# A change to a kernel

A Trainium2 kernel in raw Bass. Each change is traced through the code before it is run; then its result is given, and at the end why.

## The inputs

From the reference program:

~~~python
D_MODEL = 1024
BATCH = 1
SEQ = 256
DEPTH = 4
DEC_BATCH = 8
DEC_SEQ = 4
PAST_LEN = 256
PAGE_SIZE = 128
N_MIXERS = 3
N_A = (DEPTH + 2) // 3
N_B = (DEPTH + 1) // 3
N_C = DEPTH // 3
D_FF = 2816
NORM_EPS = 1e-6
RWKV_HEAD_DIM = 64
RWKV_HEADS = D_MODEL // RWKV_HEAD_DIM
RWKV_DECAY_LORA = 64
RWKV_AAA_LORA = 64
RWKV_MV_LORA = 32
RWKV_GATE_LORA = 160
RWKV_LNX_EPS = 64e-5
DIFF_HEADS = 8
DIFF_HEAD_DIM = 64
DIFF_E = 2 * DIFF_HEAD_DIM
DIFF_WIDTH = DIFF_HEADS * DIFF_E
SUBLN_EPS = 1e-5
Q_BLOCK = 128
REL_BUCKETS = 32
REL_MAX_EXACT = 16
REL_MAX_DIST = 128
GDN_HEADS = 8
GDN_DK = 128
GDN_DV = 128
GDN_CONV = 4
GDN_CHUNK = 64
GDN_QKV = GDN_HEADS * (2 * GDN_DK + GDN_DV)
GDN_IN = GDN_QKV + GDN_HEADS * GDN_DV + 2 * GDN_HEADS
kernel_name = 'hybrid_rwkv7_diffattn_gdn_macaron_step'
~~~

The reference program's inputs, by name, type and shape:

~~~text
x_prompt: float32 [1, 256, 1024]
x_sample: float32 [8, 4, 1024]
state_rwkv_wkv: float32 [2, 8, 16, 64, 64]
state_rwkv_shift: float32 [2, 8, 1024]
cache_attn_k: float32 [1, 20, 128, 8, 128]
cache_attn_v: float32 [1, 20, 128, 8, 128]
state_gdn: float32 [1, 8, 8, 128, 128]
state_gdn_conv: float32 [1, 8, 3, 3072]
page_table: int32 [8, 2]
norm_w: float32 [4, 3, 1024]
final_norm_w: float32 [1024]
ffn_w_gate: float32 [4, 2, 1024, 2816]
ffn_w_up: float32 [4, 2, 1024, 2816]
ffn_w_down: float32 [4, 2, 2816, 1024]
rwkv_mu: float32 [2, 6, 1024]
rwkv_w_rkv: float32 [2, 3, 1024, 1024]
rwkv_w_o: float32 [2, 1024, 1024]
rwkv_w0: float32 [2, 1024]
rwkv_w1: float32 [2, 1024, 64]
rwkv_w2: float32 [2, 64, 1024]
rwkv_a0: float32 [2, 1024]
rwkv_a1: float32 [2, 1024, 64]
rwkv_a2: float32 [2, 64, 1024]
rwkv_g1: float32 [2, 1024, 160]
rwkv_g2: float32 [2, 160, 1024]
rwkv_k_k: float32 [2, 1024]
rwkv_k_a: float32 [2, 1024]
rwkv_r_k: float32 [2, 16, 64]
rwkv_lnx_w: float32 [2, 1024]
rwkv_lnx_b: float32 [2, 1024]
rwkv_v0: float32 [1, 1024]
rwkv_v1: float32 [1, 1024, 32]
rwkv_v2: float32 [1, 32, 1024]
attn_w_qkv: float32 [1, 1024, 3072]
attn_w_o: float32 [1, 1024, 1024]
attn_lambda: float32 [1, 4, 64]
attn_subln_w: float32 [1, 128]
rel_bias: float32 [32, 8]
gdn_w_in: float32 [1, 1024, 4112]
gdn_conv_w: float32 [1, 4, 3072]
gdn_a_log: float32 [1, 8]
gdn_dt_bias: float32 [1, 8]
gdn_norm_w: float32 [1, 128]
gdn_w_o: float32 [1, 1024, 1024]
~~~

## The kernel

This version passes the check below. Parts that the changes do not touch are left out, as marked.

~~~python
import math
import numpy as np
import concourse.bass as bass
from concourse import mybir
from contextlib import ExitStack
D = 1024
SEQ = 256
DEC_B, DEC_T = 8, 4
NS = DEC_B * DEC_T
NT = SEQ + NS
CH = D // 128
DFF = 2816
FCH = DFF // 128
DEPTH = 4
EPS = 1e-6
SLOTS = 4
GU_UNITS = FCH // 2
DN_UNITS = 8
FFN_UNITS = GU_UNITS + DN_UNITS
PIECES = 2 * FFN_UNITS
PARTS = CH + FCH
# ... lines 22 to 29 left out
def constant_table():
    m = np.arange(128)[:, None]
    n = np.arange(128)[None, :]
    parts, at = {}, 0
    cols = []
    def put(name, a):
        nonlocal at
        a = np.asarray(a, np.float32)
        full = np.zeros((128, a.shape[1]), np.float32)
        full[:a.shape[0]] = a
        cols.append(full)
        parts[name] = (at, at + a.shape[1])
        at += a.shape[1]
# ... lines 43 to 80 left out
AH = 8
PAST = 256
PAGE = 128
BUCKETS = 32
NEG = -1e30
FAR = PAST + DEC_T - 1
FN = FAR + 1 + 128
SK = PAST + NS
LAM_INIT = 0.8 - 0.6 * math.exp(-0.3)
# ... lines 90 to 94 left out
def attention_constants():
    parts, cols, at = {}, [], 0
    def put(name, a):
        nonlocal at
        full = np.zeros((128, a.shape[1]), np.float32)
        full[:a.shape[0]] = a
        cols.append(full)
        parts[name] = (at, at + a.shape[1])
        at += a.shape[1]
# ... lines 104 to 107 left out
    for i in range(DEC_T):
# ... lines 109 to 111 left out
        one = np.zeros((BUCKETS + 1, SK))
        one[np.where(dist >= 0, bucket_of(np.maximum(dist, 0)), BUCKETS), key] = 1
# ... lines 114 to 120 stand in the diff
    f32 = mybir.dt.float32
    ALU = mybir.AluOpType
    ACT = mybir.ActivationFunctionType
    AX = mybir.AxisListType
    ctx = ExitStack()
    with ctx:
        def sb(name, shape, dt=f32):
# ... lines 128 to 136 left out
        wflat = work[:, :, :, :].rearrange("p a c n -> p (a c n)")
        silu = wflat[:, 2 * FCH * NT:(2 * FCH + 2) * NT].rearrange("p (f n) -> p f n", n=NT)
        prod = wflat[:, (2 * FCH + 2) * NT:(2 * FCH + 4) * NT].rearrange("p (f n) -> p f n", n=NT)
        def part(name, at, shape):
            return nc.alloc_sbuf_tensor_at(name, [128] + shape, mybir.dt.float32r, offset=work_at + 4 * at)
# ... lines 142 to 146 left out
        h_hi = part("h_hi", w_at + 8192, [CH, NT])
        h_lo = part("h_lo", w_at + 8192 + CH * NT, [CH, NT])
# ... lines 149 to 155 left out
        rinv = sb("rinv", [128, NT])
# ... lines 157 to 160 left out
        ident = const("ident")
        ones = const("ones")
        eps_col = sb("eps_col", [128, 4])
        prm = sb("prm", [128, 512])
        banks = ctx.enter_context(nc.psum_tensor("banks", [128, 8, 512], f32))
        bank = [banks[:, i] for i in range(8)]
# ... lines 167 to 176 left out
        half_done = sem("half_done")
        slot_full = [sem(f"slot{i}_full") for i in range(SLOTS)]
# ... lines 179 to 182 left out
        act_hi_ready = sem("act_hi_ready")
        act_lo_ready = sem("act_lo_ready")
        x_updated = sem("x_updated")
        squared = sem("squared")
        ssq_done = sem("ssq_done")
        rms_done = sem("rms_done")
        rinv_done = sem("rinv_done")
        h_ready = sem("h_ready")
# ... lines 191 to 198 left out
        NORM = vec(t["norm_w"].rearrange("l j (c q) -> (l j c) q", q=128), 96)
# ... lines 200 to 210 left out
        SUBLN = vec(t["attn_subln_w"], 1)
# ... lines 212 to 215 left out
        unit_base = {}
# ... lines 217 to 234 left out
        for s, (kind, n) in enumerate(stages):
# ... lines 236 to 251 left out
        def HD(unit, halves):
            return 2 * SLOTS + sum(u[1] for u in units[0:max(unit, 0)]) + 2 * min(unit, 0) + halves
# ... lines 254 to 257 left out
        def full(unit):
            return 16 * sum(len(u[0]) for u in units[unit % SLOTS:unit + 1:SLOTS])
        def split_credit(s):
            return 2 * SLOTS + PIECES * ffn_before[s]
        def W(i):
            return work[:, i]
# ... lines 264 to 275 left out
        hflat = h[:, :, :].rearrange("p c n -> p (c n)")
# ... lines 277 to 290 left out
        seqBK = [XTfin, Yc, scr[:, 2560:3072].rearrange("p (c n) -> p c n", n=64)] + [spare(RT_, 64 * i) for i in range(1, 4)]
        seqS = work[:, K_:V_ + 1, :, 0:256].rearrange("p a c n -> p (a c) n")
# ... lines 293 to 300 stand in the diff
        omka = hflat[:, 2272:2280]
# ... lines 302 to 329 left out
        proj_evac = sem("proj_evac")
# ... lines 331 to 374 left out
        split_hi = sem("split_hi")
        split_lo = sem("split_lo")
# ... lines 377 to 388 left out
        invy_raw = sem("invy_raw")
# ... lines 390 to 397 stand in the diff
            owner = max(s for s in unit_base if unit_base[s] <= N)
            k = 2 * CH if N - unit_base[owner] < GU_UNITS else FCH // 2
            return ring[:, N % SLOTS, 0:256 * k].rearrange("p (k c) -> p k c", c=256)[:, :, 128 * e:128 * e + 128], k
        OPEN = 3
        def reversed_queries(qt):
            return slice(127, None, -1) if qt == 0 else slice(255, 127, -1)
# ... lines 404 to 414 stand in the diff
                seen[s_] = seen.get(s_, 0) + n
                eng.wait_ge(s_, seen[s_])
# ... lines 417 to 421 left out
        for s, (kind, n) in enumerate(stages):
            proj_before[s] = sum(PRODUCTS[k](i) for k, i in stages[:s])
# ... lines 424 to 448 stand in the diff
        acol = sb("acol", [128, 32])
        neg_max, expsum, rcp, coef = (acol[:, 4 * i:4 * i + 4] for i in range(4))
        lam_col, sub_col = acol[:, 16:17], acol[:, 17:18]
# ... lines 452 to 457 stand in the diff
        attn_in = sem("attn_in")
        lam_sums = cs_ready
        lam_exp = p_prev_ready
        rel_const = sem("rel_const")
# ... lines 462 to 467 left out
        rel_rows_ready = last_cols_ready
# ... lines 469 to 482 left out
        page_in = [sem(f"page_in{i}") for i in range(4)]
# ... lines 484 to 492 left out
        s_summed = sprob_ready
# ... lines 494 to 540 left out
        BETA, G_, EGC, NEGC, EDL, EGL, BEDL, NBETA = range(8)
# ... lines 542 to 625 left out
        at = 0
# ... lines 627 to 638 left out
        def _(sp):
# ... lines 640 to 691 left out
        def _(pe):
# ... lines 693 to 710 left out
            def norm(k, at=0):
                pe.wait_ge(presummed, len(PRESUM) * (k + 1))
                for c in (5, 6, 7):
                    pe.wait_ge(squared, 8 * k + c + 1)
                    last = nc.tensor.matmul(bank[at][:, 0:NT], ones[:, :], h[:, c, :], start=(c == 5), stop=(c == 7))
                last.then_inc(ssq_done, 1)
            def three_products(out, w_hi_k, w_lo_k, x_hi_k, x_lo_k, start, stop):
                nc.tensor.matmul(out, w_hi_k, x_hi_k, start=start, stop=False)
                nc.tensor.matmul(out, w_lo_k, x_hi_k, start=False, stop=False)
                return nc.tensor.matmul(out, w_hi_k, x_lo_k, start=False, stop=stop)
# ... lines 721 to 735 left out
            def unit_in(N):
                pe.wait_ge(slot_full[N % SLOTS], full(N))
            def square(N, src, d0, banks_free):
                for d in range(8):
                    if d % 4 == 0:
                        unit_in(N + d // 4)
                    banks_free(d)
                    w = ring[:, (N + d // 4) % SLOTS, :].rearrange("p (k n) -> p k n", n=512)
                    for k in range(CH):
                        last = nc.tensor.matmul(bank[(d0 + d) % 8][:, 0:NT], w[:, k, 128 * (d % 4):128 * (d % 4) + 128],
                                                src[:, k, :], start=(k == 0), stop=(k == CH - 1))
                    last.then_inc(half_done, 1)
# ... lines 748 to 1101 left out
                                                    skip_group_check=True)
                last.then_inc(seq_new_raw, 1)
# ... lines 1104 to 1112 stand in the diff
                after(rel_rows_ready)
                for a in range(2):
# ... lines 1115 to 1119 left out
                def page_transposes(u):
                    b_, a = divmod(u, 2)
                    if a == 0:
                        after(page_in[b_ % 4], 32)
                    for q in range(4):
# ... lines 1125 to 1131 stand in the diff
                    after(pageT_ready_act)
                    after(pageT_ready_dve)
# ... lines 1134 to 1139 left out
                def four_sequences(u0):
# ... lines 1141 to 1145 left out
                            after(sbias_ready, 2)
                        last = page_scores(u)
# ... lines 1148 to 1155 stand in the diff
                        nc.tensor.matmul(bank[6 + sub][32 * (hd % 4):32 * (hd % 4) + 32, NS * (hd // 4):NS * (hd // 4) + NS],
                                         W(Q_)[HALVES[sub], hd, SEQ:], W(1)[HALVES[sub], hd, SEQ:], start=True, stop=True)
# ... lines 1158 to 1177 left out
                def scores(n):
                    hd, qt = jobs[n]
# ... lines 1180 to 1190 left out
                def values(n):
                    hd, qt = jobs[n]
# ... lines 1193 to 1199 left out
                def page_values(b_):
                    if b_ % 4 == 0:
                        after(diff_apart_ready)
                    after(page_in[b_ % 4], 32)
                    for g in range(2):
# ... lines 1205 to 1211 stand in the diff
                            last = nc.tensor.matmul(bank[7][32 * (hd % 4):32 * (hd % 4) + 32, 128 * (hd // 4):128 * (hd // 4) + 128],
                                                    diffT_new[:, 32 * hd:32 * hd + 32], aval[0:NS, 2, 128 * hd:128 * hd + 128],
# ... lines 1214 to 1235 left out
                split_square(s, b + 6)
                after(og_ready, 5)
# ... lines 1238 to 1244 stand in the diff
                                               conv_rows[:, 128 * c:128 * c + 128], ident[0:24, 0:24])
                last.then_inc(prev_raw, 1)
# ... lines 1247 to 1557 left out
            def gdn_turn(c):
                after(got_ready)
                for hp in range(4):
# ... lines 1561 to 1570 stand in the diff
                    attention(s)
                if kind == "gdn":
                    gdn(s)
# ... lines 1574 to 1580 stand in the diff
                    with pe.Fori(0, 2) as i:
                        for j in range(4):
                            half = j % 2
                            for dc in range(2):
                                if half == 0:
                                    pe.wait_ge(x_updated, i * 4 + (8 * (s + 1) - 4 + 2 * (j // 2) + dc + 1))
                                pe.wait_ge(w_lo_ready, i * 8 + (w0 + FCH + 2 * j + dc + 1))
                                for k in range(11):
                                    if k == 0 and dc == 0 and j < 2:
                                        pe.wait_ge(act_lo_ready, parts + CH + 11 * (half + 1))
                                    last = three_products(bank[4 + 2 * (j // 2) + dc][:, 0:NT], w_hi[dc][:, k, :], w_lo[dc][:, k, :],
                                                          hid_hi[:, 11 * half + k, :], hid_lo[:, 11 * half + k, :],
                                                          half == 0 and k == 0, half == 1 and k == 10)
# ... lines 1594 to 1600 stand in the diff
                    last = nc.tensor.transpose(bank[4 + c % 2 ][0:tn, 128 * i:128 * i + 128],
                                               h[:, c, t0:t0 + tn], ident[:, :])
                last.then_inc(y_transposed, 1)
        @block.scalar
        def _(act):
# ... lines 1606 to 1608 left out
            def norm(k):
                for c in (6, 7):
                    square_x(k, c)
                root(k, 0)
            def root(k, at):
# ... lines 1614 to 1620 stand in the diff
            def first_pieces(k):
                high_part(unit_base[k], 0)
# ... lines 1623 to 1628 left out
            def out_w_high(s, N, d):
                bufs = out_w_hi[stages[s][0]]
                if d % 4 == 0:
                    act.wait_ge(slot_full[(N + d // 4) % SLOTS], full(N + d // 4))
# ... lines 1633 to 1658 left out
            def rwkv(s, j):
# ... lines 1660 to 1751 left out
            def chunk_rhs(g):
                after(chunk_r_raw)
                nc.scalar.copy(RU[:, 4 * g:4 * g + 4, :].rearrange("p c n -> p (c n)"), bank[RU_BANK[g]][:, 0:256]).then_inc(chunk_r_ready, 1)
            def chunk_solve(g):
                after(chunk_u_raw)
                nc.scalar.copy(RU[:, 4 * g:4 * g + 4, :].rearrange("p c n -> p (c n)"), bank[RU_BANK[g]][:, 256:512]).then_inc(chunk_u_ready, 1)
            def sample_transposed(b):
                after(seq_t_raw)
                nc.scalar.copy(seqT[b][:, 0:4].rearrange("p c b n -> p (c b n)"), bank[0 if b % 2 else 1][:, :]).then_inc(seq_t_ready_act, 1)
# ... lines 1761 to 1791 stand in the diff
                    for e in range(2):
                        last = nc.scalar.copy(akey[0:tn, i, 512 * e:512 * e + 512], bank[e][0:tn, :])
# ... lines 1794 to 1832 left out
            def gdn(s):
# ... lines 1834 to 1937 left out
            def sample_copy(a):
                after(sread_raw)
                nc.scalar.copy(sRead[:, :, a, :], bank[a][:, 0:256].rearrange("p (w n) -> p w n", w=2)).then_inc(sread_ready, 1)
            def queried(c):
                after(go1_raw)
                for hp in range(4):
                    last = nc.scalar.activation(gcO[:, hp, :], bank[5][:, 128 * hp:128 * hp + 128], ACT.Copy,
                                                scale=per_chunk(EGC)[:, c, hp:hp + 1])
                last.then_inc(go1_ready, 1)
            def turned(c):
                after(goT_raw)
                nc.scalar.copy(W(GO_)[:, :, RC * c:RC * c + RC].rearrange("p (h e) t -> p h e t", e=2),
                               bank[5][:, :].rearrange("p (h e t) -> p h e t", h=4, e=2)).then_inc(goT_ready, 1)
            for s, (kind, n) in enumerate(stages):
                m, b = ffn_before[s], unit_base[s]
                if kind != "ffn":
                    norm(s)
                if kind == "attn":
                    attention(s)
                if kind == "gdn":
                    gdn(s)
                if kind == "rwkv":
                    rwkv(s, n)
                if kind == "ffn":
# ... lines 1962 to 1964 left out
                    for u in range(GU_UNITS):
                        for e in range(2):
                            f = FCH * m + 2 * u + e
                            act.wait_ge(half_done, HD(b + u, e + 1))
# ... lines 1969 to 1972 left out
                            nc.scalar.copy(hid_hi[:, 2 * u + e, :], prod[:, e, :]).then_inc(act_hi_ready, 1)
                    for u in range(GU_UNITS, FFN_UNITS):
                        v = u - GU_UNITS
                        for e in range(2):
                            c = v // 2 * 2 + e
                            if u < FFN_UNITS - 1 or leads_to_ffn(s):
                                act.wait_ge(half_done, HD(b + u, e + 1))
                                if c == CH - 1 and v % 2:
# ... lines 1981 to 1987 stand in the diff
            norm(len(stages))
        @block.vector
        def _(dve):
            dve.wait_ge(prm_transposed, 1)
            nc.vector.tensor_copy(prm[:, 0:N_NORM], bank[0][:, 0:N_NORM]).then_inc(prm_ready, 1)
# ... lines 1993 to 1996 left out
            def inverse_rms(k):
                dve.wait_ge(rms_done, k + 1)
                nc.vector.reciprocal(rinv[:, :], rms[:, :]).then_inc(rinv_done, 1)
                dve.wait_ge(rinv_done, k + 1)
            def norm(k, g):
                inverse_rms(k)
                for c in range(CH):
# ... lines 2004 to 2011 stand in the diff
                raw, k = weight_piece(N, e)
                owner = max(s for s in unit_base if unit_base[s] <= N)
                dve.wait_ge(w_hi_ready, PIECES * ffn_before[owner] + 2 * (N - unit_base[owner]) + e + 1)
                nc.vector.tensor_tensor(w_lo[e][:, 0:k, :], raw, w_hi[e][:, 0:k, :], ALU.subtract).then_inc(w_lo_ready, 1)
            after = follow(dve)
            steps = [0]
            def link(ins):
                steps[0] += 1
                ins.then_inc(dve_step, 1)
                dve.wait_ge(dve_step, steps[0])
            V = nc.vector
            TT = nc.vector.tensor_tensor
            def rwkv(s, j):
# ... lines 2025 to 2034 left out
                def with_inverse(i):
                    t, n, _ = own_part(i)
                    inverse = bank[SPREAD_BANK[i]][:, 0:CH * n].rearrange("p (c n) -> p c n", n=n)
                    after(rk_sum, 3 if i == 0 else 1)
                    TT(W(AT_)[:, :, t], W(AT_)[:, :, t], inverse, ALU.mult)
# ... lines 2040 to 2046 stand in the diff
                for i in range(1, DEC_T):
                    TT(xs[:, :, :, i], us[:, :, :, i - 1], us[:, :, :, i], ALU.subtract)
                link(TT(xs[:, :, :, 0], shift_cols[:, :, :], us[:, :, :, 0], ALU.subtract))
                for i, m in enumerate((1, 4, 5, 3, 0, 2)):
                    if i == 5:
                        dve.wait_ge(proj_evac, base + n_products(j) - 24)
# ... lines 2053 to 2056 left out
                        TT(W(SW_), W(P_), W(SW_), ALU.subtract).then_inc(cs_prev_ready, 1)
                    if i >= 2:
                        dve.wait_ge(half_done, (HD(b, 1), HD(b, 2), HD(b, 4), HD(b + 3, 4))[i - 2])
# ... lines 2060 to 2210 left out
            def add_to_x(s, unit, d0=0):
                for e in range(2):
                    low_part(unit_base[s + 1], e)
                for c in range(CH):
                    dve.wait_ge(half_done, HD(unit + c // 4, c % 4 + 1))
                    TT(x[:, c, :], x[:, c, :], bank[(d0 + c) % 8][:, 0:NT], ALU.add).then_inc(x_updated, 1)
# ... lines 2217 to 2219 left out
            def chunk_output(c, g):
# ... lines 2221 to 2223 left out
                link(TT(T64[:, heads], T64[:, heads], bank[OS_BANK[g]][:, 256:512].rearrange("p (c n) -> p c n", n=64), ALU.add))
                TT(T64[:, heads], T64[:, heads], PL[:, heads, c:c + 1].broadcast_to([128, 4, 64]), ALU.mult).then_inc(chunk_state_ready, 1)
# ... lines 2226 to 2256 stand in the diff
                after(s_raw)
# ... lines 2258 to 2263 stand in the diff
                    TT(score[:, w, :, PAST:SK], bank[6 + w][:, 0:2 * NS].rearrange("p (a n) -> p a n", a=2), sbias[:, :, PAST:SK], ALU.add)
                    last = TT(score[:, w, :, 0:PAST], score[:, w, :, 0:PAST], scored(w), ALU.add)
                link(last)
                V.tensor_reduce(neg_max, score.rearrange("p w a n -> p (w a) n"), axis=AX.X, op=ALU.max, negate=True).then_inc(s_biased, 1)
# ... lines 2268 to 2286 left out
                def maxima(n):
                    nk = 128 * (jobs[n][1] + 1)
                    after(score_raw)
                    c, hd, back = 2 * (n % 2), jobs[n][0], 128 - 128 * jobs[n][1]
                    both_ = banks[:, c:c + 2, 0:nk]
# ... lines 2292 to 2302 left out
                def copy_out(n):
                    hd, qt = jobs[n]
# ... lines 2305 to 2323 left out
            def gdn(s):
# ... lines 2325 to 2507 left out
                V.reciprocal(rinv[0:RH, :], rms[0:RH, :]).then_inc(og_ready, 1)
# ... lines 2509 to 2516 left out
                add_to_x(s, b + 9, 4)
# ... lines 2518 to 2524 stand in the diff
                    gdn(s)
# ... lines 2526 to 2530 left out
                if kind == "ffn":
                    b = unit_base[s]
                    if s == 0:
# ... lines 2534 to 2537 left out
                        nc.vector.tensor_copy(prm[:, N_NORM:NROWS], bank[5][:, N_NORM:NROWS]).then_inc(prm_ready, 1)
# ... lines 2539 to 2541 left out
                    for u in range(GU_UNITS):
                        for e in range(2):
                            f = 2 * u + e
# ... lines 2545 to 2570 stand in the diff
                dve.wait_ge(y_transposed, c + 1)
# ... lines 2572 to 2575 left out
        def _(pool):
# ... lines 2577 to 2588 left out
            def presum(k):
                for i, (c, other) in enumerate(PRESUM):
# ... lines 2591 to 2593 left out
                    nc.gpsimd.tensor_tensor(h[:, c, :], h[:, c, :], h[:, other, :], ALU.add).then_inc(presummed, 1)
                pool.wait_ge(presummed, len(PRESUM) * (k + 1))
            def rwkv_loads(s, j):
# ... lines 2597 to 2603 stand in the diff
                    pool.wait_ge(v_stored, 16)
                    pool.dma_start(W(BONUS_), vfirst_dram).then_inc(vfirst_in, 16)
            def rwkv(s, j):
                base = proj_before[s]
# ... lines 2608 to 2610 left out
                if not j:
                    pool.wait_ge(proj_evac, base + 28 + 8)
# ... lines 2613 to 2637 left out
                for hp in range(CH):
                    if hp >= 6:
                        pool.wait_ge(seq_new_raw, 4 * j + 1)
                    nc.gpsimd.tensor_tensor(seqBK[hp % 6], seqKB[:, hp:hp + 1, :].broadcast_to([128, DEC_B, 64]),
                                            const("row_seq").unsqueeze(2).broadcast_to([128, DEC_B, 64]), ALU.mult).then_inc(seq_bk_ready, 1)
                after(seq_new_ready, CH)
                for g in range(2):
                    dst = t["rwkv_wkv_s"][j, 4 * g:4 * g + 4].rearrange("b (q h) v k -> h v (b q) k", h=4)
                    for i in range(4):
# ... lines 2647 to 2653 stand in the diff
                pool.dma_start(page_ids[:, :], t["page_table"].rearrange("b g -> (b g)").unsqueeze(0)).then_inc(page_ids_in, 16)
                pool.wait_ge(page_ids_in, 16)
                pool.wait_ge(consts_set, 4)
                nc.gpsimd.memset(rel_ext[BUCKETS:BUCKETS + 1, :], NEG).then_inc(rel_const, 1)
            def load_pages(b_, cache):
                n_pool = t[cache].shape[1]
                for g in range(2):
# ... lines 2661 to 2669 stand in the diff
                after(apart_zeroed)
                pool.wait_ge(proj_evac, proj_before[s] + 8)
# ... lines 2672 to 2677 left out
                for b_ in range(4, DEC_B):
                    pool.wait_ge(pageT_raw, 2 * (b_ - 4) + 2)
# ... lines 2680 to 2715 left out
            def gdn(s):
# ... lines 2717 to 2818 left out
    for name, shape in OUTPUTS:
# ... lines 2820 to 2823 left out
~~~

## The check

Each version is built for the chip and then run in the instruction-level simulator with its race detector on. The run must end, and the outputs must be finite and agree with the reference within bounds. A version can fail by a data race, a semaphore race, a deadlock, NaN or inf, wrong values, a read of memory that it has not written, or a refusal by the build. The simulator fills memory that was never written with NaN and refuses most reads of bytes that still belong to an earlier tile.

## Change 1, to the kernel above

~~~diff
--- before.py
+++ after.py
@@ -114,7 +114,6 @@
         put(f"sample{i}", one)
     own = (np.arange(128) // DEC_T % DEC_B)[:, None] == (np.arange(NS) // DEC_T)[None, :]
     put("other", np.where(own, 0, NEG))
-    put("flip", np.eye(128)[::-1])
     return np.concatenate(cols, 1), parts
 ATTN_ARRAY, ATTN_COLS = attention_constants()
 def program(nc, t, stages):
@@ -293,8 +292,9 @@
         lastc = wflat[:, 24 * NT - 100:24 * NT - 28].rearrange("p (c n) -> p c n", n=9)
         ffn_before = {s: sum(k == "ffn" for k, _ in stages[:s]) for s in range(len(stages) + 1)}
         centered_before = {s: sum({"rwkv": CH, "attn": 1}.get(k, 0) for k, _ in stages[:s]) for s in range(len(stages))}
-        split_before = {s: 2 * CH * sum(k in ("rwkv", "attn") for k, _ in stages[:s]) for s in range(len(stages))}
-        mixers_before = {s: s - ffn_before[s] for s in range(len(stages) + 1)}
+        split_before = {s: sum({"rwkv": 2 * CH, "attn": 5 * CH}.get(k, 0) for k, _ in stages[:s]) for s in range(len(stages))}
+        normed_before = {s: sum(k in ("rwkv", "gdn") for k, _ in stages[:s]) for s in range(len(stages) + 1)}
+        gained_before = {s: sum({"ffn": PARTS, "attn": CH}.get(k, 0) for k, _ in stages[:s]) for s in range(len(stages) + 1)}
         shift_rows = W(SV_).rearrange("p c n -> p (c n)")[0:8, 0:D]
         shift_out = W(SV_).rearrange("p c n -> p (c n)")[0:9, D:2 * D]
         shift_cols = W(LORA_).rearrange("p c n -> p (c n)")[:, 5 * NT:5 * NT + 64].rearrange("p (c b) -> p c b", b=8)
@@ -390,8 +390,12 @@
         so_raw = sem("so_raw")
         st_new_raw = sem("st_new_raw")
         prod_ready = x_transposed
-        def ffn_gain(s):
+        def split_gain(s):
+            if stages[s][0] == "attn":
+                return NORM + 8 * 4
             return NORM + 8 * (3 * (stages[s][1] // 2) + 2 * (stages[s][1] % 2))
+        def leads_to_split(s):
+            return s + 1 < len(stages) and stages[s + 1][0] in ("ffn", "attn")
         def leads_to_ffn(s):
             return s + 1 < len(stages) and stages[s + 1][0] == "ffn"
         def weight_piece(N, e):
@@ -404,11 +408,13 @@
         def out_piece(unit, d, lo=False):
             return (ring_lo if lo else ring)[:, (unit + d // 4) % SLOTS, :].rearrange("p (k n) -> p k n", n=512)[:, :, 128 * (d % 4):128 * (d % 4) + 128]
         def out_w_hi_count(s, d):
-            return split_before[s] + d + 1 + (CH if d >= OPEN else 0)
+            return out_before(s) + d + 1 + (CH if d >= OPEN else 0)
         def out_x_hi_count(s, c):
-            return split_before[s] + OPEN + c + 1
+            return out_before(s) + OPEN + c + 1
         def out_lo_count(s, w=None, x=None):
-            return split_before[s] + (x + 1 if w is None else CH + w + 1)
+            return out_before(s) + (x + 1 if w is None else CH + w + 1)
+        def out_before(s):
+            return split_before[s] + (3 * CH if stages[s][0] == "attn" else 0)
         def follow(eng):
             seen = {}
             def after(s_, n=1):
@@ -424,25 +430,30 @@
         Q_, AO_ = 0, 3
         ATOK = wflat[:, 4 * CH * NT:4 * CH * NT + 6144].rearrange("p (w t n) -> p w t n", w=2, t=3)
         akey, aval = ATOK[:, 0], ATOK[:, 1]
-        pages = wflat[:, 15360:23552].rearrange("p (b g n) -> p b g n", b=4, g=2)
-        acon = wflat[:, 23552:23552 + ATTN_ARRAY.shape[1]]
+        pages = [(hflat[:, 0:2048] if i == 3 else wflat[:, 15360 + 2048 * i:17408 + 2048 * i]).rearrange("p (g n) -> p g n", g=2)
+                 for i in range(4)]
+        N_BUCKET_COLS = ATTN_COLS["other"][0]
+        acon = wflat[:, 2 * CH * NT:2 * CH * NT + N_BUCKET_COLS]
+        other_rows = wflat[:, 21504:21536]
+        in_w_hi = [part(f"in_w_hi{i}", at, [CH, 128]) for i, at in enumerate((26624, CH * NT, 2 * CH * NT, 4 * CH * NT))]
         scrA = wflat[:, 25600:27648]
         prob = scrA[:, 0:1024].rearrange("p (a w n) -> p a w n", a=2, w=2)
         pdiff = scrA[:, 1024:1536].rearrange("p (a n) -> p a n", a=2)
         probT = scrA[:, 1536:2048].rearrange("p (a k n) -> p a k n", a=2, k=2)
         fbias = wflat[0:AH, 4 * CH * NT + 2048:4 * CH * NT + 2048 + FN]
+        REL_AT = 2048 + FN
         ao_flat = W(AO_).rearrange("p c n -> p (c n)")
         lamw = ao_flat[:, 0:256].rearrange("p (a n) -> p a n", a=4)
         rel_ext = ao_flat[0:BUCKETS + 1, 256:264]
         sbias = ao_flat[:, 264:264 + 2 * SK].rearrange("p (a n) -> p a n", a=2)
         score = ao_flat[:, 1024:1024 + 4 * SK].rearrange("p (w a n) -> p w a n", w=2, a=2)
-        hankel = hflat[:, 0:2048].rearrange("p (h n) -> p h n", h=8)
+        hankel = wflat[:, 22016:24064].rearrange("p (h n) -> p h n", h=8)
         atok_flat = wflat[:, 4 * CH * NT:4 * CH * NT + 6144]
         pageT = [atok_flat[:, 1024 * i:1024 * i + 1024] for i in range(2)]
-        rel_rows = atok_flat[0:BUCKETS + 1, 4096:5120].rearrange("p (a i r) -> p a i r", a=2, i=DEC_T)
-        q_apart = scrA.rearrange("p (h b n) -> p h b n", h=AH, b=DEC_B)
-        diffT = acon[:, 0:512].rearrange("p (a g r) -> p a g r", a=2, g=2)
-        diffT_new = acon[0:NS, 512:768]
+        rel_rows = atok_flat[0:BUCKETS + 1, REL_AT:REL_AT + 1024].rearrange("p (a i r) -> p a i r", a=2, i=DEC_T)
+        q_apart = atok_flat[:, REL_AT + 1024:REL_AT + 3072].rearrange("p (h b n) -> p h b n", h=AH, b=DEC_B)
+        diffT = wflat[:, 24064:24576].rearrange("p (a g r) -> p a g r", a=2, g=2)
+        diffT_new = wflat[0:NS, 24576:24832]
         APART = 28
         diff_apart = atok_flat[:, 0:APART + 2048]
         sample_out = atok_flat[:, 2112:2368]
@@ -452,6 +463,8 @@
         lam_tmp = acol[:, 20:24]
         page_ids = sb("page_ids", [1, 16], mybir.dt.int32)
         bias_dram = nc.dram_tensor("bias_by_distance", (AH, FN), f32, kind="Internal").ap()
+        def in_buffer(q):
+            return in_w_hi[0 if q % 2 == 0 else 1 + q // 8]
         def acon_at(name, p=128):
             a, b = ATTN_COLS[name]
             return acon[0:p, a:b]
@@ -1104,9 +1117,24 @@
             def attention(s):
                 b = unit_base[s]
                 base = proj_before[s]
-                pe.wait_ge(h_ready, 8 * (mixers_before[s] + 1))
-                square(b, h, 0, lambda d: None)
-                after(attn_in, 16 * 3)
+                def project(i, d0, banks_free):
+                    for d in range(8):
+                        unit = b + 2 * i + d // 4
+                        if d % 4 == 0:
+                            unit_in(unit)
+                        banks_free(d)
+                        pe.wait_ge(split_lo, split_before[s] + 8 * i + d + 1)
+                        w_hi_d, w_lo_d = in_buffer(8 * i + d), out_piece(b + 2 * i, d, True)
+                        for k in range(CH):
+                            if i == 0 and d == 0:
+                                pe.wait_ge(act_lo_ready, gained_before[s] + k + 1)
+                            last = three_products(bank[(d0 + d) % 8][:, 0:NT], w_hi_d[:, k, :], w_lo_d[:, k, :], h_hi[:, k, :], h_lo[:, k, :],
+                                                  k == 0, k == CH - 1)
+                        last.then_inc(half_done, 1)
+                        if i == 0 and d == 0:
+                            norm(s, 7)
+                project(0, 0, lambda d: pe.wait_ge(rms_done, s + 1) if d == 7 else None)
+                after(attn_in, 16 * 4)
                 after(rel_const)
                 pe.wait_ge(proj_evac, base + 8)
                 nc.tensor.matmul(bank[6][0:AH, 0:FN], rel_ext, acon_at("by_distance", BUCKETS + 1), start=True, stop=True).then_inc(fb_raw, 1)
@@ -1125,7 +1153,7 @@
                         for g in range(2):
                             c = 128 * (4 * a + q)
                             last = nc.tensor.transpose(bank[2 * (u % 2) + q // 2][:, 256 * (q % 2) + 128 * g:256 * (q % 2) + 128 * g + 128],
-                                                       pages[:, b_ % 4, g, c:c + 128], ident)
+                                                       pages[b_ % 4][:, g, c:c + 128], ident)
                     last.then_inc(pageT_raw, 1)
                 def page_scores(u):
                     b_, a = divmod(u, 2)
@@ -1148,8 +1176,8 @@
                     last.then_inc(s_raw, 1)
                 four_sequences(0)
                 for i in (1, 2):
-                    square(b + 2 * i, h, 6, lambda d: pe.wait_ge(proj_evac, base + 8 * i + d - 7) if i == 2 else
-                           after(s_summed) if d == 6 else None)
+                    project(i, 6, lambda d: pe.wait_ge(proj_evac, base + 8 * i + d - 7) if i == 2 else
+                            after(s_summed) if d == 6 else None)
                 pe.wait_ge(proj_evac, base + 24)
                 for hd in range(AH):
                     for sub in range(2):
@@ -1205,7 +1233,7 @@
                         for hd in range(AH):
                             c = APART + 32 * (32 * g + 4 * hd + b_ % 4) - DEC_T * b_
                             last = nc.tensor.matmul(bank[7][32 * (hd % 4):32 * (hd % 4) + 32, 128 * (hd // 4):128 * (hd // 4) + 128],
-                                                    diff_apart[:, c:c + 32], pages[:, b_ % 4, g, 128 * hd:128 * hd + 128],
+                                                    diff_apart[:, c:c + 32], pages[b_ % 4][:, g, 128 * hd:128 * hd + 128],
                                                     start=(b_ == 0 and g == 0 and hd < 4), stop=False, skip_group_check=True)
                     if b_ == DEC_B - 1:
                         for hd in range(AH):
@@ -1238,7 +1266,7 @@
             def gdn(s):
                 b = unit_base[s]
                 base = proj_before[s]
-                pe.wait_ge(h_ready, 8 * (mixers_before[s] + 1))
+                pe.wait_ge(h_ready, 8 * (normed_before[s] + 1))
                 after(conv_in, 16)
                 for c in range(24):
                     last = nc.tensor.transpose(bank[6 + c // 12][:, 24 * (c % 12):24 * (c % 12) + 24],
@@ -1561,10 +1589,10 @@
                     last = nc.tensor.transpose(bank[5][:, 128 * hp:128 * hp + 128], gcO[:, hp, :], ident)
                 last.then_inc(goT_raw, 1)
             for s, (kind, n) in enumerate(stages):
-                if kind != "ffn":
+                if kind in ("rwkv", "gdn"):
                     norm(s)
-                    if kind != "rwkv":
-                        pe.wait_ge(h_ready, 8 * (mixers_before[s] + 1))
+                    if kind == "gdn":
+                        pe.wait_ge(h_ready, 8 * (normed_before[s] + 1))
                 b = unit_base[s]
                 m = ffn_before[s]
                 if kind == "attn":
@@ -1574,7 +1602,7 @@
                 if kind == "rwkv":
                     rwkv(s, n)
                 if kind == "ffn":
-                    w0, parts = split_credit(s), PARTS * m
+                    w0, parts = split_credit(s), gained_before[s]
                     gate_up_unit(w0 + 1, FCH * m + 1, parts, lambda: (s or other_parameters(), norm(s, 4)))
                     with pe.Fori(1, GU_UNITS) as i:
                         gate_up_unit(i * 2 + (w0 + 1), i * 2 + (FCH * m + 1))
@@ -1594,7 +1622,7 @@
                                 last.then_inc(half_done, 1)
             norm(len(stages))
             for c in range(CH):
-                pe.wait_ge(h_ready, 8 * mixers_before[len(stages)] + c + 1)
+                pe.wait_ge(h_ready, 8 * normed_before[len(stages)] + c + 1)
                 if c >= 2:
                     pe.wait_ge(y_copied, 3 * (c - 1))
                 for i, (t0, tn) in enumerate(TOK_TILES):
@@ -1614,7 +1642,7 @@
                 act.wait_ge(ssq_done, k + 1)
                 nc.scalar.activation(rms[:, :], bank[at][:, 0:NT], ACT.Sqrt, scale=1.0 / D, bias=eps_col[:, 0:1]).then_inc(rms_done, 1)
             def gained(k, c):
-                g = ffn_gain(k)
+                g = split_gain(k)
                 act.wait_ge(x_updated, 8 * k + c + 1)
                 nc.scalar.activation(h_hi[:, c, :], x[:, c, :], ACT.Copy, scale=prm[:, g + c:g + c + 1]).then_inc(act_hi_ready, 1)
                 nc.scalar.activation(h[:, c, :], x[:, c, :], ACT.Square).then_inc(squared, 1)
@@ -1761,31 +1789,37 @@
                 after(seq_t_raw)
             def attention(s):
                 b = unit_base[s]
-                def projected(i):
-                    for d in range(8):
-                        act.wait_ge(half_done, HD(b + 2 * i + d // 4, d % 4 + 1))
-                        src = bank[(6 * (i > 0) + d) % 8]
-                        if i == 0:
-                            for qt in range(2):
-                                nc.scalar.activation(W(Q_)[:, d, reversed_queries(qt)], src[:, 128 * qt:128 * qt + 128], ACT.Copy, scale=0.125)
-                            nc.scalar.activation(W(Q_)[:, d, SEQ:], src[:, SEQ:NT], ACT.Copy, scale=0.125).then_inc(proj_evac, 1)
-                        else:
-                            nc.scalar.copy(W(i)[:, d, :], src[:, 0:NT]).then_inc(proj_evac, 1)
+                def in_w_high(q):
+                    if q % 4 == 0:
+                        act.wait_ge(slot_full[(b + q // 4) % SLOTS], full(b + q // 4))
+                    if q >= 2:
+                        act.wait_ge(half_done, HD(b + (q - 2) // 4, (q - 2) % 4 + 1))
+                    nc.scalar.copy(in_buffer(q)[:, :, :], out_piece(b, q)).then_inc(split_hi, 1)
                 def page_copies(u0):
                     for u in range(u0, u0 + 8):
                         after(pageT_raw)
                         nc.scalar.copy(pageT[u % 2][:, 0:512], bank[2 * (u % 2)][:, :]).then_inc(pageT_ready_act, 1)
-                projected(0)
+                        if u in (1, 3):
+                            in_w_high(8 + u // 2)
+                in_w_high(0)
+                for c in (6, 7):
+                    gained(s, c)
+                in_w_high(1)
+                root(s, 7)
+                for q in range(2, 6):
+                    in_w_high(q)
                 after(lam_sums)
                 nc.scalar.activation(lam_tmp[:, 2:4], lam_tmp[:, 0:2], ACT.Exp).then_inc(lam_exp, 1)
+                for q in (6, 7):
+                    in_w_high(q)
                 after(fb_raw)
                 nc.scalar.copy(fbias, bank[6][0:AH, 0:FN]).then_inc(fb_ready, 1)
                 for a in range(2):
                     after(sbias_raw)
                     nc.scalar.copy(sbias[:, a, :], bank[(7, 5)[a]][:, 0:SK]).then_inc(sbias_ready, 1)
                 page_copies(0)
-                for i in (1, 2):
-                    projected(i)
+                for q in range(10, 24):
+                    in_w_high(q)
                 page_copies(8)
                 for i, (t0, tn) in enumerate(TOK_TILES):
                     after(ktok_raw)
@@ -1981,7 +2015,7 @@
                                     gained(s + 1, c)
                                 high_part(b + u + 1, e)
                                 if c < CH - 1 and v % 2:
-                                    if leads_to_ffn(s):
+                                    if leads_to_split(s):
                                         gained(s + 1, c)
                                     else:
                                         square_x(s + 1, c)
@@ -2004,8 +2038,8 @@
                     nc.vector.scalar_tensor_tensor(h[:, c, :], x[:, c, :], prm[:, g + c:g + c + 1], rinv[:, :],
                                                    ALU.mult, ALU.mult).then_inc(h_ready, 1)
             def gained(k, c):
-                g = ffn_gain(k)
-                dve.wait_ge(act_hi_ready, PARTS * ffn_before[k] + c + 1)
+                g = split_gain(k)
+                dve.wait_ge(act_hi_ready, gained_before[k] + c + 1)
                 nc.vector.scalar_tensor_tensor(h_lo[:, c, :], x[:, c, :], prm[:, g + c:g + c + 1], h_hi[:, c, :],
                                                ALU.mult, ALU.subtract).then_inc(act_lo_ready, 1)
             def low_part(N, e):
@@ -2040,7 +2074,7 @@
                     TT(W(BT_)[:, :, t], W(BT_)[:, :, t], inverse, ALU.mult).then_inc(mixed_ready, 1)
                 b = unit_base[s]
                 base = proj_before[s]
-                dve.wait_ge(h_ready, 8 * (mixers_before[s] + 1))
+                dve.wait_ge(h_ready, 8 * (normed_before[s] + 1))
                 xx, us = W(XX_), h[:, :, SEQ:].rearrange("p c (b t) -> p c b t", t=DEC_T)
                 xs = xx[:, :, SEQ:].rearrange("p c (b t) -> p c b t", t=DEC_T)
                 V.tensor_scalar(xx[:, :, 0:1], h[:, :, 0:1], -1.0, None, ALU.mult)
@@ -2226,31 +2260,57 @@
             def sample_transposed(b):
                 after(seq_t_raw, 2)
                 V.tensor_copy(seqT[b][:, 4:8].rearrange("p c b n -> p (c b n)"), bank[2 if b % 2 else 3][:, :]).then_inc(seq_t_ready_dve, 1)
+            def in_w_low(s, q):
+                unit = unit_base[s]
+                dve.wait_ge(split_hi, split_before[s] + q + 1)
+                TT(out_piece(unit, q, True), out_piece(unit, q), in_buffer(q)[:, :, :], ALU.subtract).then_inc(split_lo, 1)
             def attention(s):
                 b = unit_base[s]
-                after(attn_in, 48)
-                link(TT(lamw[:, 0, :], lamw[:, 0, :], lamw[:, 1, :], ALU.mult))
-                link(TT(lamw[:, 2, :], lamw[:, 2, :], lamw[:, 3, :], ALU.mult))
-                V.reduce_sum(lam_tmp[:, 0:1], lamw[:, 0, :], axis=AX.X)
-                V.reduce_sum(lam_tmp[:, 1:2], lamw[:, 2, :], axis=AX.X).then_inc(lam_sums, 1)
-                after(lam_exp)
-                link(TT(lam_col, lam_tmp[:, 2:3], lam_tmp[:, 3:4], ALU.subtract))
-                link(V.tensor_scalar(lam_col, lam_col, LAM_INIT, None, ALU.add))
-                V.tensor_scalar(sub_col, prm[:, SUBLN:SUBLN + 1], 1.0 - LAM_INIT, None, ALU.mult)
-                link(V.memset(rel_rows, 0.0))
-                rr = rel_rows.rearrange("p a i (h b q) -> p a i h b q", h=4, b=DEC_B)
-                after(rel_const)
-                for i in range(DEC_T):
-                    for a in range(2):
-                        last = V.tensor_copy(rr[:, a, i, :, :, i], rel_ext[:, 4 * a:4 * a + 4].unsqueeze(2).broadcast_to([BUCKETS + 1, 4, DEC_B]))
-                last.then_inc(rel_rows_ready, 1)
+                def projected(q):
+                    i, d = divmod(q, 8)
+                    dve.wait_ge(half_done, HD(b + q // 4, q % 4 + 1))
+                    src = bank[(6 * (i > 0) + d) % 8]
+                    if i == 0:
+                        both_ = lambda a: a.rearrange("p (b n) -> p b n", b=2)
+                        V.scalar_tensor_tensor(both_(W(Q_)[:, d, 0:SEQ])[:, :, reversed_queries(0)], both_(src[:, 0:SEQ]), 0.125,
+                                               both_(rinv[:, 0:SEQ]), ALU.mult, ALU.mult)
+                        V.scalar_tensor_tensor(W(Q_)[:, d, SEQ:], src[:, SEQ:NT], 0.125, rinv[:, SEQ:], ALU.mult, ALU.mult).then_inc(proj_evac, 1)
+                    else:
+                        TT(W(i)[:, d, :], src[:, 0:NT], rinv[:, :], ALU.mult).then_inc(proj_evac, 1)
                 def page_copies(u0):
                     for u in range(u0, u0 + 8):
                         after(pageT_raw)
                         V.tensor_copy(pageT[u % 2][:, 512:1024], bank[2 * (u % 2) + 1][:, :]).then_inc(pageT_ready_dve, 1)
+                        if u in (2, 4):
+                            in_w_low(s, 7 + u // 2)
+                in_w_low(s, 1)
+                inverse_rms(s)
+                for q in range(8):
+                    projected(q)
+                    if q + 2 < 8:
+                        in_w_low(s, q + 2)
+                    if q == 2:
+                        after(attn_in, 64)
+                        link(TT(lamw[:, 0, :], lamw[:, 0, :], lamw[:, 1, :], ALU.mult))
+                        link(TT(lamw[:, 2, :], lamw[:, 2, :], lamw[:, 3, :], ALU.mult))
+                        V.reduce_sum(lam_tmp[:, 0:1], lamw[:, 0, :], axis=AX.X)
+                        V.reduce_sum(lam_tmp[:, 1:2], lamw[:, 2, :], axis=AX.X).then_inc(lam_sums, 1)
+                        V.tensor_scalar(sub_col, prm[:, SUBLN:SUBLN + 1], 1.0 - LAM_INIT, None, ALU.mult)
+                        link(V.memset(rel_rows, 0.0))
+                        rr = rel_rows.rearrange("p a i (h b q) -> p a i h b q", h=4, b=DEC_B)
+                    if q == 4:
+                        after(rel_const)
+                        for i in range(DEC_T):
+                            for a in range(2):
+                                last = V.tensor_copy(rr[:, a, i, :, :, i], rel_ext[:, 4 * a:4 * a + 4].unsqueeze(2).broadcast_to([BUCKETS + 1, 4, DEC_B]))
+                        last.then_inc(rel_rows_ready, 1)
+                    if q == 6:
+                        after(lam_exp)
+                        link(TT(lam_col, lam_tmp[:, 2:3], lam_tmp[:, 3:4], ALU.subtract))
+                        link(V.tensor_scalar(lam_col, lam_col, LAM_INIT, None, ALU.add))
                 after(sbias_ready, 2)
                 for a in range(2):
-                    last = TT(sbias[:, a, PAST:SK], sbias[:, a, PAST:SK], acon_at("other"), ALU.add)
+                    last = TT(sbias[:, a, PAST:SK], sbias[:, a, PAST:SK], other_rows, ALU.add)
                 link(last)
                 scored = lambda w: bank[4 + w][:, :].rearrange("p (a n) -> p a n", a=2)
                 page_copies(0)
@@ -2258,6 +2318,10 @@
                 for w in range(2):
                     last = TT(score[:, w, :, 0:PAST], scored(w), sbias[:, :, 0:PAST], ALU.add)
                 last.then_inc(s_summed, 1)
+                for q in range(8, 24):
+                    projected(q)
+                    if q + 2 < 24:
+                        in_w_low(s, q + 2)
                 page_copies(8)
                 after(s_raw)
                 for w in range(2):
@@ -2518,7 +2582,6 @@
             for s, (kind, n) in enumerate(stages):
                 m = ffn_before[s]
                 if kind == "attn":
-                    norm(s, NORM + 8 * 4)
                     attention(s)
                 if kind == "gdn":
                     norm(s, NORM + 8 * 7)
@@ -2545,26 +2608,28 @@
                             dve.wait_ge(half_done, HD(b + u, e + 1))
                             nc.vector.tensor_tensor(silu[:, e, :], bank[2 * e][:, 0:NT], rinv[:, :], ALU.mult)
                             if f >= 2:
-                                dve.wait_ge(act_lo_ready, PARTS * m + CH + f - 1)
+                                dve.wait_ge(act_lo_ready, gained_before[s] + CH + f - 1)
                             nc.vector.tensor_tensor(prod[:, e, :], bank[2 * e + 1][:, 0:NT], rinv[:, :], ALU.mult).then_inc(gate_up_free, 1)
                             low_part(b + u + 1, e)
                             dve.wait_ge(silu_done, FCH * m + f + 1)
                             nc.vector.tensor_tensor(prod[:, e, :], silu[:, e, :], prod[:, e, :], ALU.mult).then_inc(prod_ready, 1)
-                            dve.wait_ge(act_hi_ready, PARTS * m + CH + f + 1)
+                            dve.wait_ge(act_hi_ready, gained_before[s] + CH + f + 1)
                             nc.vector.tensor_tensor(hid_lo[:, f, :], prod[:, e, :], hid_hi[:, f, :], ALU.subtract).then_inc(act_lo_ready, 1)
                     for u in range(GU_UNITS, FFN_UNITS):
                         v = u - GU_UNITS
                         for e in range(2):
                             c = v // 2 * 2 + e
+                            if u == FFN_UNITS - 1 and e == 0 and leads_to_split(s) and not leads_to_ffn(s):
+                                in_w_low(s + 1, 0)
                             if v % 2:
                                 dve.wait_ge(half_done, HD(b + u, e + 1))
                                 nc.vector.scalar_tensor_tensor(x[:, c, :], bank[4 + c % 4][:, 0:NT], 0.5, x[:, c, :],
                                                                ALU.mult, ALU.add).then_inc(x_updated, 1)
-                            if c == CH - 1 and v % 2 and leads_to_ffn(s):
+                            if c == CH - 1 and v % 2 and leads_to_split(s):
                                 gained(s + 1, c)
                             if u < FFN_UNITS - 1 or leads_to_ffn(s):
                                 low_part(b + u + 1, e)
-                            if c < CH - 1 and v % 2 and leads_to_ffn(s):
+                            if c < CH - 1 and v % 2 and leads_to_split(s):
                                 gained(s + 1, c)
             norm(len(stages), FINAL)
             for c in range(CH):
@@ -2597,7 +2662,7 @@
                 pool.wait_ge(x_updated, 8 * s + 1)
                 pool.dma_start(shift_rows, t["state_rwkv_shift"][j]).then_inc(shift_in, 16)
                 for c in range(CH):
-                    pool.wait_ge(h_ready, 8 * mixers_before[s] + c + 1)
+                    pool.wait_ge(h_ready, 8 * normed_before[s] + c + 1)
                     nc.gpsimd.tensor_tensor(W(XX_)[:, c, 1:SEQ], h[:, c, 0:SEQ - 1], h[:, c, 1:SEQ], ALU.subtract).then_inc(xx_ready, 1)
                 pool.wait_ge(xx_ready, CH * (j + 1))
                 if j:
@@ -2647,7 +2712,8 @@
                         pool.dma_start(dst[i], seqS[HALVES[g], :, 64 * i:64 * i + 64]).then_inc(state_stored, 16)
             def attention_loads(s):
                 pool.wait_ge(x_updated, 8 * (s + 1))
-                pool.dma_start(acon, t["attn_consts"]).then_inc(attn_in, 16)
+                pool.dma_start(acon, t["attn_consts"][:, 0:N_BUCKET_COLS]).then_inc(attn_in, 16)
+                pool.dma_start(other_rows, t["attn_consts"][:, N_BUCKET_COLS:N_BUCKET_COLS + NS]).then_inc(attn_in, 16)
                 pool.dma_start(lamw.rearrange("p a n -> p (a n)"),
                                t["attn_lambda"][0].rearrange("a n -> (a n)").unsqueeze(0).broadcast_to([128, 256])).then_inc(attn_in, 16)
                 pool.dma_start(rel_ext[0:BUCKETS], t["rel_bias"]).then_inc(attn_in, 16)
@@ -2661,9 +2727,11 @@
                     i = 2 * b_ + g
                     page = nc.gpsimd.value_load(page_ids[0:1, i:i + 1], min_val=0, max_val=n_pool - 1)
                     src = t[cache][0].rearrange("g p h e -> g p (h e)")[bass.ds(page, 1)].rearrange("g p n -> (g p) n")
-                    pool.dma_start(pages[:, b_ % 4, g, :], src).then_inc(page_in[b_ % 4], 16)
+                    pool.dma_start(pages[b_ % 4][:, g, :], src).then_inc(page_in[b_ % 4], 16)
             def attention(s):
                 for b_ in range(4):
+                    if b_ == 3:
+                        pool.wait_ge(ssq_done, s + 1)
                     load_pages(b_, "cache_attn_k")
                 after(rel_const)
                 nc.gpsimd.memset(q_apart, 0.0).then_inc(apart_zeroed, 1)
~~~

### Trace

1. The diff, in order.
 - `flip` leaves the constants. `split_before`, `normed_before` and `gained_before` replace or rescale count bases.
 - `split_gain`, `leads_to_split` and `out_before` are added.
 - `pages[3]` moves to `hflat`. `acon`, `other_rows`, `hankel`, `rel_rows`, `q_apart` and `diffT` move inside `wflat`. Four `in_w_hi` buffers appear.
 - PE: `project` replaces `square` in attention, with `norm(s, 7)` inside it. The PE stage loop calls `norm(s)` only for rwkv and gdn.
 - ACT: `in_w_high`, `gained(s, 6)`, `gained(s, 7)` and `root(s, 7)` enter `attention`. The FFN tail uses `leads_to_split`.
 - DVE: `in_w_low` and `projected` enter. The FFN tail calls `in_w_low(s + 1, 0)`. `norm` is removed for attn.
 - Pool: four loads on `attn_in`, and a wait on `ssq_done` before page 3.

2. Layout, with CH*NT = 2304. Q is 0..2304, K 2304..4608, V 4608..6912, AO 6912..9216, ATOK 9216..15360. The `in_w_hi` buffers are 26624..27648, 2304..3328, 4608..5632 and 9216..10240. `acon` starts at 4608. `rel_rows` is 11652..12676 and `q_apart` 12676..14724, which meet without overlap. Does q=9 overwrite live `acon`? `in_w_high(9)` is issued at u=3 of `page_copies(0)`, after ACT has passed both `sbias_raw` waits, so the printed bias matmuls are finished. Does q=17 overwrite live `pageT[0]`? It waits for `half_done` of q=15, and PE reaches that after `four_sequences(0)`. The Trainium skill's TensorE page has matmuls completing in program order. Both close.

3. Split counts. Attention makes 24 input splits and 16 output splits, 40 = 5*CH. `out_before` adds 3*CH = 24. DVE low parts run 0 (FFN tail), 1, then 2..7, then 8 and 9 at u=2 and u=4, then 10..23. ACT high parts are 0, 1, 2..5, 6, 7, 8 and 9 at u=1 and u=3, then 10..23. The orders agree.

4. Page 3 in `h`: the load waits `ssq_done, s + 1`, so the square-sum matmuls have read `h` by then. That closes the h reader. In `attn_in`, four DMAs give 64, and both consumers wait for 64.

5. Banks. `project(0, 0, ...)` uses banks 0 to 7, and d=7 waits `rms_done, s + 1` before writing bank 7, where `norm(s, 7)` put the square sum. For i=1, d=6 takes bank 4 after `s_summed`. For i=2, q=16+d waits `base + 9 + d`, exactly the evacuation of q=8+d from the same bank. Closed, provided ACT reads the sum from bank 7 at the right time.

6. That proviso leads to ACT's stage loop. Its printed text, in no hunk of the diff, is:
 `if kind != "ffn": norm(s)` then `if kind == "attn": attention(s)`.
 The PE loop was changed to `if kind in ("rwkv", "gdn")`; ACT's was not. So for attn ACT first issues `square_x(s, 6)`, `square_x(s, 7)`, `root(s, 0)`, and only afterwards `attention(s)`, whose first line is `in_w_high(0)`.

7. Can ACT get through this extra `norm(s)`? `root(s, 0)` has `act.wait_ge(ssq_done, k + 1)` with k = s. PE adds one to `ssq_done` per norm. Norms 0..s-1 give s. The increment to s+1 comes only from `norm(s, 7)` in `project`, placed after the eight k-steps of d=0 (`if i == 0 and d == 0: norm(s, 7)`).

8. What does d=0 need? `pe.wait_ge(split_lo, split_before[s] + 1)`. The producer is `in_w_low(s, 0)` on DVE, called in the preceding FFN at `u == FFN_UNITS - 1 and e == 0`, u = 18. It begins with `dve.wait_ge(split_hi, split_before[s] + 1)`.

9. Who raises `split_hi` to that value? Earlier rwkv stages contribute 16 each, which is all that `split_before` holds. With one rwkv before this attn, 16 are present and 17 is required. The next increment is `in_w_high(0)` in ACT's `attention(s)`, queued behind `root(s, 0)`. The Trainium skill's PSUM page calls the ScalarE queue strict FIFO, and the wait stands in that engine's instruction stream, so `in_w_high(0)` cannot pass it.

10. The cycle is: ACT at `root(s, 0)` waits for `ssq_done` s+1; PE waits for `split_lo`; DVE waits for `split_hi`; ACT supplies `split_hi` only after `root(s, 0)`. Could another path supply it? The FFN tail on ACT for u = 18 is skipped, since `leads_to_ffn(s)` is false for a following attn, and its printed calls are `high_part`, `gained` and `square_x`, none of them `in_w_high`. No other printed line increments `split_hi` in this interval.

11. An even earlier stop is likely. DVE places `in_w_low(s + 1, 0)` before the `x_updated` increments of c = 6 and 7. ACT's `square_x(s, 6)` needs the updated chunk 6, as `gained` shows with `x_updated, 8 * k + c + 1`. The body of `square_x` is left out, but step 10 does not rest on it. PE has a second block too: `act_lo_ready` for k = 6 and 7 needs DVE past the same wait.

12. Could a race or bad value be met first? The duplicate squares and the read of bank 0 by `root(s, 0)` would matter only if ACT advanced, which it does not. Before attention, the FFN tail merely changes who forms `h_hi` and `h_lo` for c = 0..5, counted by `gained_before`: 30 per FFN, 8 per attn, consistent on both engines. Lines left out hold some buffer placements, such as the output high-part buffers, and decide nothing here.

13. Forecast: the new input-split pipeline is coherent in itself, but ACT still runs the old `norm(s)` ahead of it. The three-engine wait cycle holds on every schedule, at the start of the attention stage, ahead of any possible data fault. The run should stop with instructions waiting for ever.

Verdict before the run: it deadlocks (chance of passing: 4 in 100).

### Result

The version deadlocked.

~~~text
DeadlockException: Deadlock detected!
simulate(): machine quiescent with 24 timeline(s) still parked — deadlock:
  core 0 I-16156: parked on SemWait { wait: SyncWait { sync_type: semaphore, id: 119, ant_name: Some("x_updated"), wait_mode: sem_ge_imm, wait_value: Some(39), wait_reg: None }, receive_overhead_ns: 8 }
  core 0 I-19728: parked on SemWait { wait: SyncWait { sync_type: semaphore, id: 182, ant_name: Some("split_hi"), wait_mode: sem_ge_imm, wait_value: Some(17), wait_reg: None }, receive_overhead_ns: 7 }
[cut]
~~~

## Trying a fix

Step 6 named the fault, ACT's unchanged `norm(s)`, and step 11 its earlier stop: at s = 4, `square_x(4, 6)` likely waits for `x_updated` 8*4 + 7 = 39, while DVE's `in_w_low(4, 0)` waits for `split_hi` 16 + 1 = 17. The message is cut after these.

~~~diff
--- before.py
+++ after.py
@@ -1985,5 +1985,5 @@
             for s, (kind, n) in enumerate(stages):
                 m, b = ffn_before[s], unit_base[s]
-                if kind != "ffn":
+                if kind in ("rwkv", "gdn"):
                     norm(s)
                 if kind == "attn":
~~~

ACT now reaches `in_w_high(0)` straight after the FFN tail, so `split_hi` becomes 17, DVE goes on to `x_updated` 39 and 40, and `gained` supplies chunks 6 and 7. `squared` then gains exactly eight for the stage. The remaining risk is a buffer overlap or count in left-out lines that the deadlock hid; the printed counts and the order of the input splits agree, so a pass is likely. Chance of passing: 84 in 100.

The patched version passed the check.

The pass confirms that ACT's old norm call was the whole obstacle and that no later fault stopped this run; the version was not run on a chip. It cures the wait cycle, adds no order and gives up no part of the change. That `square_x` was the parked waiter remains a guess at left-out lines. The printed PE and DVE stage loops need no such edit.

## Why change 1 failed

The deciding rule comes from the code: each engine takes its waits in program order, and here each missing increment stands behind its own engine's wait for the other's. With `square_x(4, 6)` as the waiter for 39, ACT and DVE alone close the cycle. Before the change, DVE's FFN tail had no `in_w_low(s + 1, 0)` ahead of the last chunks of x, so ACT's `norm(s)` could wait for them safely. A chip would be harmed too: the debugging page of the Trainium skill lists unsatisfiable semaphore waits as a cause of hangs (not run).

The trace in hindsight. The forecast was right. Step 6 decided it, and steps 8 and 9 derived the `split_hi` count that the message prints. Step 10, "ACT at `root(s, 0)` waits for `ssq_done` s+1", is, with that waiter, false for the actual stop, which puts ACT at `square_x(s, 6)`, before `root`. Step 13, "The three-engine wait cycle holds on every schedule, at the start of the attention stage", is false likewise: the cycle closes between ACT and DVE, with DVE still at u = 18 of the FFN. Step 12, "the FFN tail merely changes who forms `h_hi` and `h_lo` for c = 0..5", is false too: the tail ahead of attention formed neither before the change, and on DVE it now also holds `in_w_low(s + 1, 0)` and `gained` for c = 6 and 7. Step 11 had this earlier stop as "likely", and the result supports it. Steps 2 to 5 are consistent with the pass of the patched version.

To carry over. When part of a stage moves into another routine, check every engine's code for the old call. For each increment that another engine waits for, compare the waits queued ahead of it with what the waiting engine still has queued behind its own wait.
